# A change to a kernel

A Trainium2 kernel in Tile. Each change is traced through the code before it is run; then its result is given, and at the end why.

## The inputs

From the reference program:

~~~python
D_MODEL = 1024
BATCH = 1
SEQ = 256
DEPTH = 2
RMS_EPS = 1e-6
ROPE_THETA = 500000.0
SSD_HEAD_DIM = 64
SSD_D_INNER = D_MODEL
SSD_HEADS = SSD_D_INNER // SSD_HEAD_DIM
SSD_GROUPS = 4
SSD_D_STATE = 128
SSD_CONV = 4
SSD_CHUNK = 256
SSD_CONV_DIM = SSD_D_INNER + 2 * SSD_GROUPS * SSD_D_STATE
DIL_PAIRS = ((128, 1), (512, 4), (2048, 16))
DIL_HEAD_DIM = 64
DIL_HEADS_PER_GROUP = 8
DIL_HEADS = DIL_HEADS_PER_GROUP * len(DIL_PAIRS)
DIL_QKV = DIL_HEADS * DIL_HEAD_DIM
DIL_OUT = DIL_HEADS_PER_GROUP * DIL_HEAD_DIM
MOBA_HEAD_DIM = 64
MOBA_WIDTH = D_MODEL
MOBA_HEADS = MOBA_WIDTH // MOBA_HEAD_DIM
MOBA_BLOCK = 256
MOBA_TOPK = 3
MOBA_Q_CHUNK = 16
EVEN_IN_SIZES = (SSD_D_INNER, SSD_CONV_DIM, SSD_HEADS, DIL_QKV, DIL_QKV, DIL_QKV, DIL_OUT)
EVEN_IN = sum(EVEN_IN_SIZES)
EVEN_MIX = SSD_D_INNER + DIL_OUT
ODD_IN = 4 * MOBA_WIDTH
N_EVEN = (DEPTH + 1) // 2
N_ODD = DEPTH // 2
kernel_name = "hybrid_ssd_dilated_moba_trunk"
~~~

The reference program's inputs, by name, type and shape:

~~~text
x: float32 [1, 256, 1024]
even_norm_w: float32 [1, 1024]
even_w_in: float32 [1, 1024, 8208]
even_conv_w: float32 [1, 2048, 4]
even_conv_b: float32 [1, 2048]
even_dt_bias: float32 [1, 16]
even_a_log: float32 [1, 16]
even_d_skip: float32 [1, 16]
even_ssd_norm_w: float32 [1, 1024]
even_q_norm: float32 [1, 64]
even_k_norm: float32 [1, 64]
even_w_out: float32 [1, 1536, 1024]
odd_norm_w: float32 [1, 1024]
odd_w_in: float32 [1, 1024, 4096]
odd_q_norm: float32 [1, 64]
odd_k_norm: float32 [1, 64]
odd_w_out: float32 [1, 1024, 1024]
~~~

## The kernel

This version passes the check below. Parts that the changes do not touch are left out, as marked.

~~~python
import heapq
from collections import deque
from contextlib import ExitStack, contextmanager
import numpy as np
import concourse.bass as bass
import concourse.tile as tile
from concourse import mybir
from concourse._compat import with_exitstack
F32 = mybir.dt.float32
F32R = mybir.dt.float32r
AF = mybir.ActivationFunctionType
ALU = mybir.AluOpType
AX = mybir.AxisListType
PSUM = bass.MemoryType.PSUM
DRAM = bass.MemoryType.DRAM
D = 1024
S = 256
P = 128
NT = 2
KD = D // P
EPS = 1e-6
NSH = 16
NEV = 8208
Z0, XS0, B0, C0, DT0, Q0, K0, V0, G0 = 0, 1024, 2048, 2560, 3072, 3088, 4624, 6160, 7696
M_G0, M_G1, M_G2, M_CB, TRI, IDN, ROPE = 0, 384, 512, 640, 1024, 1280, 1408
NCONST = ROPE + 4 * 32
R_SSD, R_CB, R_QK, R_CW, R_DTB = 0, 8, 24, 28, 92
NROWS = 93
NWARM = 11
FIRST = 3
NK2, NP384, NRAW, NW, AHEAD = 15, 18, 3, 3, 2
ORDER0 = "q2 v0 k01_0 B C xs1 xs0 z1 dt q01_0 z0 v1 k2 k01_1 v2 q01_1 g".split()
ORDER1 = "q0 k0 v0 g0 q1 k1 v1 g1".split()
PARTS0, PARTS1 = ((0, 8), (8, 4)), ((0, 4), (4, 4))
def weight_tiles():
    def tok(w, cols, k0=0, nk=KD):
        return [(w, k0 + h, 4, 512, cols) for h in range(0, nk, 4)]
    def fm(w, c, n=512):
        return [(w, 0, 8, 256, [(c + h, 256)]) for h in range(0, n, 256)]
    i0, i1, o0, o1 = "even_w_in", "odd_w_in", "even_w_out", "odd_w_out"
    out = lambda w, parts: [t for k0, n in parts for c in range(2) for t in tok(w, [(512 * c, 512)], k0, n)]
    l0 = {"B": fm(i0, B0), "C": fm(i0, C0), "g": fm(i0, G0), "dt": []}
    for h in range(2):
        l0[f"xs{h}"], l0[f"z{h}"] = fm(i0, XS0 + 512 * h), fm(i0, Z0 + 512 * h)
    for n, b in (("q", Q0), ("k", K0)):
        l0[f"{n}2"] = tok(i0, [(b + 1024, 512)])
        for h in range(2):
            l0[f"{n}01_{h}"] = tok(i0, [(b + 256 * h, 256), (b + 512 + 256 * h, 256)])
    for g in range(3):
        l0[f"v{g}"] = tok(i0, [(V0 + 512 * g, 512)])
    l1 = {f"{n}{c}": tok(i1, [(1024 * j + 512 * c, 512)]) for j, n in enumerate("qkv") for c in range(2)}
    l1 |= {f"g{c}": fm(i1, 3072 + 512 * c) for c in range(2)}
    return ([t for n in ORDER0 for t in l0[n]] + out(o0, PARTS0) + [t for n in ORDER1 for t in l1[n]] + out(o1, PARTS1))
def laid_out(arrays):
    out = np.empty((len(weight_tiles()), P, 2048), np.float32)
    for i, (name, k0, nk, _, cols) in enumerate(weight_tiles()):
        w = np.asarray(arrays[name])[0, P * k0:P * (k0 + nk)]
        w = np.concatenate([w[:, c:c + n] for c, n in cols], axis=1)
        out[i] = w.reshape(nk, P, -1).transpose(1, 0, 2).reshape(P, 2048)
    return out
class View:
    def __init__(self, tile_, ap):
        self.tile, self.ap = tile_, ap
    def _on(self, ap):
        return View(self.tile, ap)
    @property
    def shape(self):
        return self.ap.shape
    def __getitem__(self, key):
        return self._on(self.ap[key])
    def rearrange(self, s, **k):
        return self._on(self.ap.rearrange(s, **k))
    def bitcast(self, dt):
        return self._on(self.ap.bitcast(dt))
    def unsqueeze(self, a):
        return self._on(self.ap.unsqueeze(a))
    def to_broadcast(self, shape):
        return self._on(self.ap.to_broadcast(shape))
    def pattern(self, offset, ap):
        return self._on(bass.AP(self.ap.tensor, self.ap.offset + offset, ap))
    def region(self):
        t = self.tile
        if t.whole:
            return slice(0, 1), np.zeros(1, np.int64)
        (pitch, np_), free = self.ap.ap[0], self.ap.ap[1:]
        p0, e0 = divmod(self.ap.offset, t.pitch)
        idx = np.array([e0])
        for st, n in free:
            if st:
                idx = (idx[:, None] + st * np.arange(n)[None, :]).ravel()
        return slice(p0 // 32, (p0 + np_ - 1) // 32 + 1), idx
    def place(self):
        ap = self.ap
        if self.tile.tag.name == "scratch":
            return ap
        return bass.AP(self.tile.buffer(ap.dtype), ap.offset, ap.ap)
class LogicalTile:
    def __init__(self, tag, whole):
        self.tag, self.whole = tag, whole
        self.pitch = tag.pitch
        n = 1 if whole else self.pitch
        self.last = np.full((1 if whole else 4, n), -1, np.int64)
        self.readers = []
        self.seq = len(tag.tiles)
        tag.tiles.append(self)
        self.users = 0
        self.end = 0.0
        self.slot = None
    def buffer(self, dt):
        return self.tag.buffer(self.slot, dt)
class Tag:
    def __init__(self, name, bufs):
        self.name, self.bufs, self.tiles = name, bufs, []
        self.next = 0
        self.free = [(0.0, i) for i in range(len(bufs))]
        self.views = {}
        self.pitch = bufs[0].shape[-1] if len(bufs[0].shape) == 2 else None
    def buffer(self, i, dt):
        if (i, dt) not in self.views:
            b = self.bufs[i]
            self.views[i, dt] = (b if b.dtype == dt else b.bitcast(dt)).tensor
        return self.views[i, dt]
class Op:
    __slots__ = ("engine", "method", "args", "kw", "preds", "succs", "tiles", "cost", "done", "prio", "left",
                 "ready", "start", "end", "seq", "lanes", "shape", "group")
class Recorder:
    def __init__(self, plan, name):
        self._plan, self._name = plan, name
    def __getattr__(self, method):
        return lambda *args, **kw: self._plan.record(self._name, method, args, kw)
def free_size(ap):
    n = 1
    for d in ap.shape[1:]:
        n *= d
    return n
class Plan:
    ENGINES = ("pe", "act", "dve", "pool", "sp")
    DMA_RATE = 330.0
    DMA_LATENCY = 2500.0
    LATENCY = {"pe": 110.0, "act": 60.0, "dve": 60.0, "pool": 110.0, "sp": 80.0}
    GAP = 12.0
    SWITCH = 150.0
    HOLD = 0.0
    def __init__(self, nc, sbuf, psum):
        self.nc, self.sbuf, self.psum = nc, sbuf, psum
        self.ops, self.tags, self.groups = [], {}, []
        self.delay, self.earliest = 0, 0.0
        for e in self.ENGINES:
            setattr(self, e, Recorder(self, e))
    def tag(self, name, bufs, n, dt, space):
        if name not in self.tags:
            pool = {"sb": self.sbuf, "ps": self.psum}[space]
            self.tags[name] = Tag(name, [pool.tile([128, n], dt, name=f"{name}_{i}") for i in range(bufs)])
        return self.tags[name]
    def tile(self, shape, name, bufs=1, n=None, dt=F32, space="sb"):
        size = 1
        for d in shape[1:]:
            size *= d
        tag = self.tag(name, bufs, n or size, dt, space)
        t = LogicalTile(tag, space == "ps")
        v = View(t, tag.bufs[0][:shape[0], :size])
        if len(shape) == 3:
            v = v.rearrange("p (a b) -> p a b", a=shape[1])
        elif len(shape) == 4:
            v = v.rearrange("p (a b c) -> p a b c", a=shape[1], b=shape[2])
        return v
    def scratch(self, ap):
        tag = Tag("scratch", [ap])
        return View(LogicalTile(tag, True), ap)
    @contextmanager
    def group(self):
        first = len(self.ops)
        yield
        self.groups.append([op.seq for op in self.ops[first:] if op.engine == "pe"])
    @contextmanager
    def later(self, n):
        self.delay += n
        yield
        self.delay -= n
    @contextmanager
    def not_before(self, ns):
        self.earliest = ns
        yield
        self.earliest = 0.0
    def record(self, engine, method, args, kw):
        op = Op()
        op.engine, op.method, op.args, op.kw = engine, method, args, kw
# ... lines 188 to 190 left out
        op.group = None
        outs = [args[0]] + ([kw["accum_out"]] if kw.get("accum_out") is not None else [])
        if method == "tensor_tensor_reduce":
            outs.append(args[7])
        ins = [a for a in list(args[1:]) + [v for k, v in kw.items() if k != "accum_out"]
               if isinstance(a, View) and not any(a is o for o in outs)]
        preds, tiles = set(), []
        for v in ins:
            self.touch(op, v, False, preds, tiles)
        for v in outs:
            if isinstance(v, View):
                self.touch(op, v, True, preds, tiles)
        preds.discard(-1)
        preds.discard(op.seq)
        op.preds, op.tiles, op.succs = preds, tiles, []
        for t in tiles:
            t.users += 1
        op.cost, op.done = self.price(op, outs, ins)
        self.ops.append(op)
    def touch(self, op, v, write, preds, tiles):
        t = v.tile
# ... lines 212 to 218 left out
        mask = np.zeros(t.last.shape, bool)
        mask[q, idx] = True
# ... lines 221 to 253 left out
        views = list(ins) + list(outs)
# ... lines 255 to 302 left out
        todo, now, order = len(ops), 0.0, []
# ... lines 304 to 410 left out
        for tag, tiles in need.items():
# ... lines 412 to 420 left out
    def take(self, tiles):
        for t in sorted({t for t in tiles if t.slot is None}, key=lambda t: t.seq):
            if t.tag.name == "scratch":
                continue
            f = min(t.tag.free)
            t.tag.free.remove(f)
            t.slot = f[1]
    def emit(self, tc):
        order = self.order()
        eng = {"pe": self.nc.tensor, "act": self.nc.scalar, "dve": self.nc.vector, "pool": self.nc.gpsimd,
               "sp": self.nc.sync}
        real = lambda a: a.place() if isinstance(a, View) else a
        with tc.manual_schedule():
            for op in order:
                getattr(eng[op.engine], op.method)(*[real(a) for a in op.args],
                                                   **{k: real(v) for k, v in op.kw.items()})
def host_constants():
    c = np.zeros((P, NCONST), np.float32)
    p = np.arange(P)[:, None]
    j = np.arange(S)[None, :]
    def blocks(valid):
        lo = valid(p, j[:, :P])
        hi = valid(p + P, j)
        return np.concatenate([lo, hi], axis=1)
# ... lines 445 to 469 left out
def trunk_kernel(ctx: ExitStack, tc: tile.TileContext, x, tiles_host, dtw_host, norms, xt_host, params, bparams, consts, causal_mask, out):
    nc = tc.nc
    pool = ctx.enter_context(tc.tile_pool(name="sb", bufs=1))
    dram = ctx.enter_context(tc.tile_pool(name="dr", bufs=1, space=DRAM))
    psum = ctx.enter_context(tc.tile_pool(name="ps", bufs=1, space=PSUM))
    plan = Plan(nc, pool, psum)
    pe, act, dve, gps, sp = plan.pe, plan.act, plan.dve, plan.pool, plan.sp
    count = [0]
    def sb(shape, dt=F32, tag=None, bufs=1, name=None):
        count[0] += 1
        return plan.tile(shape, tag or f"{name}_{count[0]}", bufs, dt=dt)
    def k2():
        return sb([P, 512], tag="k2", bufs=NK2)
    def p384():
        return sb([P, 384], tag="p", bufs=NP384)
    def pst(tag, shape=(P, 512)):
        tag, bufs = ("acc", 3) if tag == "acc" else ("x", 5)
        return plan.tile(shape, tag, bufs, n=512, space="ps")
    heads8 = lambda v: v.rearrange("p (h e) -> p h e", h=8)
    two = lambda v: v.rearrange("p (f s) -> p f s", f=2)
# ... lines 490 to 493 left out
        _, _, nk, n, _ = specs[i]
# ... lines 495 to 498 left out
        for size in pieces:
# ... lines 500 to 507 left out
        for size in pieces:
# ... lines 509 to 513 left out
    def weights():
        i = wpos[0]
        wpos[0] += 1
        while len(wq) < min(i + AHEAD + 1, len(specs)):
            load_split()
        return wq[i]
# ... lines 520 to 528 left out
    def load_x(t):
        for h in range(2):
            xt[t, h] = k2()
            sp.dma_start(xt[t, h], xv[:, t, 512 * h:512 * h + 512])
    def rstd_pow(dst, src, scale, eps=None):
        gps.tensor_scalar(dst, src, scale, EPS if eps is None else eps, ALU.mult, ALU.add)
        gps.tensor_tensor(dst, dst, nhalf[:, :src.shape[-1]], ALU.pow)
    class Rows:
        def __init__(self, of):
            self.of, self.r, self.eps = of, [None] * NT, [None] * NT
    ncol = sb([P, 2 * KD], name="ncol")
    all1 = sb([P, P], name="all1")
    def rms(t, rows):
        ssq = sb([P, 2], tag="ssqx", bufs=2)
        for h in range(2):
            act.activation(k2(), xt[t, h], AF.Square, accum_out=ssq[:, h:h + 1])
        r = sb([P, 3], tag="rx", bufs=4)
        dve.tensor_tensor(r[:, 0:1], ssq[:, 0:1], ssq[:, 1:2], ALU.add)
        rstd_pow(r[:, 1:2], r[:, 0:1], 1.0 / D)
        dve.tensor_scalar(r[:, 2:3], r[:, 0:1], EPS / D, EPS * EPS, ALU.mult, ALU.add)
        rows.r[t], rows.eps[t] = r[:, 1:2], r[:, 2:3]
    def along_tokens(cols):
        n = len(cols)
        d = sb([P, 512], tag="k2", bufs=NK2)
        for i, c in enumerate(cols):
            dve.tensor_scalar(d[:, P * i:P * i + P], ident, c, None, ALU.mult)
        rp = pst("s")
        pe.matmul(rp[:, :P * n], all1, d[:, :P * n], start=True, stop=True)
        return rp
    def split_scaled(hi, lo, src, col):
        act.activation(hi, src, AF.Copy, scale=col)
        dve.scalar_tensor_tensor(lo, src, col, hi.bitcast(F32), ALU.mult, ALU.subtract)
    def enter(t, h, layer):
        tp = pst("t", (P, 4, P))
        for i in range(4):
            pe.transpose(tp[:, i, :], xt[t, h][:, P * i:P * i + P], ident)
        for i in range(4):
            k, ts_ = 4 * h + i, slice(P * t, P * t + P)
            split_scaled(xh[:, k, ts_], xl[:, k, ts_], tp[:, i, :], ncol[:, KD * layer + k:KD * layer + k + 1])
    def mm3(acc, a, b, first, last):
        pe.matmul(acc, a[0], b[0], start=first, stop=False)
        pe.matmul(acc, a[0], b[1], start=False, stop=False)
        pe.matmul(acc, a[1], b[0], start=False, stop=last)
    blocks = lambda v: v.rearrange("p (i b) -> p b i", b=2)
    def proj_tok(rows_of, t_first=False, perm=False):
        accs = [pst("acc") for _ in range(NT)]
        w = {}
# ... lines 576 to 589 left out
    def proj_fm():
        acc = pst("acc", (P, 2, S))
        wh, wl = weights()
        for f in range(2):
            fs = slice(P * f, P * f + P)
            for k in range(KD):
                first, last = k == 0, k == KD - 1
                pe.matmul(acc[:, f, :], wh[:, k, fs], xh[:, k, :], start=first, stop=False)
                pe.matmul(acc[:, f, :], wh[:, k, fs], xl[:, k, :], start=False, stop=False)
                pe.matmul(acc[:, f, :], wl[:, k, fs], xh[:, k, :], start=False, stop=last)
        return acc
    def silu_fm(scale=None):
        acc = proj_fm()
        if scale is not None:
            a = two(k2())
            dve.tensor_tensor(a, acc, scale.unsqueeze(1).to_broadcast([P, 2, S]), ALU.mult)
            acc = a
        th = two(k2())
        act.activation(th, acc, AF.Tanh, scale=0.5)
        g = two(k2())
        dve.scalar_tensor_tensor(g, th, 1.0, acc, ALU.add, ALU.mult)
        return g
    def split(src):
        hi, lo = (sb([P, S], F32R, tag="mix", bufs=24) for _ in range(2))
        act.copy(hi, src)
        dve.tensor_tensor(lo, src, hi.bitcast(F32), ALU.subtract)
        return hi, lo
    def out_proj(mix, parts, finish, by_column=(), halves=False):
        accs, half_accs, nk = {}, [], len(mix)
        for k0, n in parts:
            w = {}
            last = k0 + n == nk
            def run(t, c, k, cols=slice(0, 512)):
                h, l = mix[k]
                ts_ = slice(P * t, P * t + P)
                wh, wl = w[c, (k - k0) // 4]
                kk = (k - k0) % 4
                mm3(accs[t, c], (h[:, ts_], l[:, ts_]), (wh[:, kk, cols], wl[:, kk, cols]), k == 0, k == nk - 1)
            def run_halves(k, hf):
                accs[NT - 1, 1] = half_accs[hf]
                run(NT - 1, 1, k, slice(256 * hf, 256 * hf + 256))
            if not last:
                for c in range(2):
                    for i in range(n // 4):
                        w[c, i] = weights()
                        for t in range(NT):
                            split_up = halves and (t, c) == (NT - 1, 1)
                            if k0 + i == 0:
                                if split_up:
                                    half_accs += [pst("o", (P, 256)) for _ in range(2)]
                                else:
                                    accs[t, c] = pst("o" if (t, c) == (1, 1) else "acc")
                            for k in range(k0 + 4 * i, k0 + 4 * i + 4):
                                if split_up:
# ... lines 644 to 647 left out
            else:
# ... lines 649 to 657 left out
                for hf in range(2 if halves else 0):
                    for k in range(k0, nk):
                        run_halves(k, hf)
                    finish(NT - 1, 1, half_accs[hf], hf)
    state, done, posts = {}, set(), []
    def settle():
        for item in list(posts):
            name, deps, fn = item
            if item in posts and deps <= done:
                posts.remove(item)
                fn()
                done.add(name)
                settle()
    def run_steps(steps, order, after=lambda i: None):
        for i, n in enumerate(order):
            fn = steps[n]
            fn()
            done.add(n)
            after(i)
            settle()
        assert not posts
# ... lines 679 to 682 left out
    nw4 = sb([P, 8], name="nw4")
    dcol = sb([P, 8], name="dcol")
    rope = []
    cmask = cst[:, M_G0:M_G0 + 384]
    ones = cst[:, TRI + P:TRI + P + 1]
    tri = cst[:, TRI:TRI + P]
    full1 = cst[:, TRI + P:TRI + 2 * P]
    def small_params():
        rows = sb([NROWS, P], name="rows")
        sp.dma_start(rows, params)
        sp.dma_start(cst[:, ROPE:], consts[:, ROPE:])
        sp.dma_start(bp, bass.AP(bparams.tensor, bparams.offset, [[0, P], [1, 160]]))
        tp = pst("t")
        pe.transpose(tp[:, :NROWS], rows, ident[:NROWS, :NROWS])
        dve.tensor_copy(pc, tp[:, :NROWS])
# ... lines 698 to 703 left out
        dv = bp[:, 16:32].rearrange("p (b h) -> p b h", h=2)
        dve.tensor_copy(dcol[0:64, :], dv[0:64, :, 0])
        dve.tensor_copy(dcol[64:128, :], dv[64:128, :, 1])
        for i in range(4):
            tab = sb([P, 2, NT, 16], name=f"rope{i}")
            for j in range(2):
                c0 = ROPE + 64 * (i % 2) + 32 * j
                src = cst[:, c0:c0 + 32].rearrange("p (t c) -> p t c", t=NT)
                wsl = bp[:, 32 + 32 * i + 16 * j:48 + 32 * i + 16 * j]
                gps.tensor_tensor(tab[:, j], src, wsl.unsqueeze(1).to_broadcast([P, NT, 16]), ALU.mult)
            rope.append(tab)
    def dt_path():
        with plan.not_before(24000.0):
            sp.dma_start(flat(dtw), dtw_host)
        act.copy(dthl[:, :, 0:16], dtw)
        dve.tensor_tensor(dthl[:, :, 16:32], dtw, dthl[:, :, 0:16].bitcast(F32), ALU.subtract)
        negA = sb([P, 16], name="negA")
        act.activation(negA, bp[:, 0:16], AF.Exp)
        acc = pst("o")
        for k in range(KD):
            pe.matmul(acc[:32, :S], dthl[:, k, :], xh[:, k, :], start=k == 0, stop=False)
            pe.matmul(acc[:32, :S], dthl[:, k, :], xl[:, k, :], start=False, stop=k == KD - 1)
        dtf = sb([32, S], name="dtf")
        act.activation(dtf, acc[:32, :S], AF.Identity, bias=pc[0:32, R_DTB:R_DTB + 1])
        tp = pst("o", (P, NT, 256))
        for t in range(NT):
            pe.transpose(tp[:, t, 0:32], dtf[:, P * t:P * t + P], ident[:32, :32])
        u, au, e, s, s2, q = (sb([P, 32], name=n) for n in ("u", "au", "e", "sr", "s2", "qq"))
        ut = u.rearrange("p (t h) -> p t h", t=NT)
        dve.tensor_copy(ut, tp[:, :, 0:16])
        dve.tensor_tensor(ut, ut, tp[:, :, 16:32], ALU.add)
        dve.scalar_tensor_tensor(au, u, -1.0, u, ALU.mult, ALU.max)
        act.activation(e, au, AF.Exp, scale=-1.0)
        dve.tensor_scalar(s, e, 2.0, None, ALU.add)
        dve.reciprocal(s, s)
        dve.tensor_tensor(s, s, e, ALU.mult)
        dve.tensor_tensor(s2, s, s, ALU.mult)
        dve.tensor_scalar(q, s2, 1.0 / 17, None, ALU.mult)
        for c in (15, 13, 11, 9, 7, 5, 3):
            dve.scalar_tensor_tensor(q, q, 1.0 / c, s2, ALU.add, ALU.mult)
        dve.scalar_tensor_tensor(q, q, 1.0, s, ALU.add, ALU.mult)
        dve.tensor_scalar(u, u, 0.0, None, ALU.max)
        dt = sb([P, NT, 16], name="dt")
        dve.scalar_tensor_tensor(flat(dt), q, 2.0, u, ALU.mult, ALU.add)
        a = sb([P, NT, 16], name="a")
        dve.scalar_tensor_tensor(a, dt, -1.0, negA.unsqueeze(1).to_broadcast([P, NT, 16]), ALU.mult, ALU.mult)
        cp = pst("o")
        pe.matmul(cp[:, 0:16], tri, a[:, 0, :], start=True, stop=True)
        pe.matmul(cp[:, 16:32], full1, a[:, 0, :], start=True, stop=False)
        pe.matmul(cp[:, 16:32], tri, a[:, 1, :], start=False, stop=True)
        cs = sb([P, NT, 16], name="cs")
        ncs = sb([P, NT, 16], name="ncs")
        dve.tensor_copy(flat(cs), cp[:, :32])
        dve.tensor_scalar(ncs, cs, -1.0, None, ALU.mult)
        tp = pst("o")
        for t in range(NT):
            pe.transpose(tp[:16, P * t:P * t + P], cs[:, t, :], ident)
        csr = sb([16, S], name="csr")
        dve.tensor_copy(csr, tp[:16, :S])
        cd = plan.scratch(dram.tile([16, S], F32, name="cd", tag="cd"))
        sp.dma_start(cd, csr)
        state.update(dt=dt, ncs=ncs, cd=cd)
    def conv_block(i):
        acc = proj_fm()
        xc = two(k2())
        for f in range(2):
            b = 2 * i + f
            w = lambda k: pc[:, R_CW + 16 * k + b:R_CW + 16 * k + b + 1]
            act.activation(xc[:, f, :], acc[:, f, :], AF.Identity, bias=pc[:, R_CB + b:R_CB + b + 1], scale=w(3))
            for k in (2, 1, 0):
                d = 3 - k
                dve.scalar_tensor_tensor(xc[:, f, d:], acc[:, f, :S - d], w(k), xc[:, f, d:], ALU.mult, ALU.add)
        th = two(k2())
        outs = [p384() for _ in range(2)]
        act.activation(th, xc, AF.Tanh, scale=0.5)
        for f in range(2):
            dve.scalar_tensor_tensor(outs[f][:, :S], th[:, f, :], 1.0, xc[:, f, :], ALU.add, ALU.mult)
        return outs
    def conv_step(name, i):
        def fn():
            state[name] = conv_block(i) + conv_block(i + 1)
        return fn
    def cb():
        cbm = []
        for g in range(4):
            Bg, Cg = state["B"][g], state["C"][g]
            cp = pst("s")
            pe.matmul(cp[:, 0:256], Bg[:, 0:P], Cg[:, 0:S], start=True, stop=True)
            pe.matmul(cp[:, 256:384], Bg[:, P:S], Cg[:, P:S], start=True, stop=True)
            m = p384()
            dve.tensor_tensor(m, cp[:, :384], cst[:, M_CB:M_CB + 384], ALU.mult)
            cbm.append(m)
        state["cbm"] = cbm
    def xs_tok(hf):
        def fn():
            xs, dt = state[f"xs{hf}"], state["dt"]
            out = []
            for t in range(NT):
                tp = pst("t")
                for b in range(4):
                    pe.transpose(tp[:, P * b:P * b + P], xs[b][:, P * t:P * t + P], ident)
                xd = heads8(k2())
                dve.tensor_tensor(xd, heads8(tp), dt[:, t, 8 * hf:8 * hf + 8].unsqueeze(2).to_broadcast([P, 8, 64]),
                                  ALU.mult)
                out.append(xd)
            state[f"xdt{hf}"] = out
        return fn
    def z_step(hf):
        def fn():
            state[f"z{hf}"] = [silu_fm() for _ in range(2)]
        return fn
    def ssd(hf):
        def fn():
            xs, xdt, gates, ncs, cd = (state[n] for n in (f"xs{hf}", f"xdt{hf}", f"z{hf}", "ncs", "cd"))
            ysq = sb([P, NT, 2], name=f"ysq{hf}")
            sqs, ys = [], []
            for bb in range(4):
                b, gg = 4 * hf + bb, bb // 2
                g = 2 * hf + gg
                if bb % 2 == 0:
                    csb = sb([P, 4, S], tag="qkT", bufs=4)
                    sp.dma_start(csb, cd.pattern(4 * g * S, [[0, P], [S, 4], [1, S]]))
                ms = []
                for h in (2 * b, 2 * b + 1):
                    m = p384()
                    for sl, st in ((slice(0, 256), 0), (slice(256, 384), 1)):
                        dve.tensor_scalar(m[:, sl], csb[:, h % 4, P * st:], ncs[:, st, h:h + 1], 0.0, ALU.add, ALU.min)
                    act.activation(m, m, AF.Exp)
                    dve.tensor_tensor(m, m, state["cbm"][g], ALU.mult)
                    ms.append(m)
                yp = pst("s")
                with plan.group():
                  for st, (c0, n, l0) in enumerate(((0, 256, 0), (256, 128, 128))):
                    for j in range(2):
                        pe.matmul(yp[64 * j:64 * j + 64, l0:l0 + n], xdt[st][:, 2 * bb + j, :], ms[j][:, c0:c0 + n],
                                  start=st == 0, stop=st == 1)
                y = xs[bb][:, :S]
                dve.scalar_tensor_tensor(y, y, dcol[:, b:b + 1], yp[:, :S], ALU.mult, ALU.add)
                dve.tensor_tensor(y, y, gates[bb // 2][:, bb % 2, :], ALU.mult)
                sq = p384()[:, :S]
                act.activation(sq, y, AF.Square)
                sqs.append(sq)
                ys.append(y)
                if bb % 2:
                    dve.tensor_tensor(sq, sqs[bb - 1], sq, ALU.add)
                    qp = pst("o")
                    for t in range(NT):
                        pe.matmul(qp[:, t:t + 1], sq[:, P * t:P * t + P], ones, start=True, stop=True)
                    dve.tensor_copy(ysq[:, :, gg], qp[:, 0:2])
            rstd_pow(flat(ysq), flat(ysq), 1.0 / (256 * 16))
            ybc = two(along_tokens([ysq[:, t, gg:gg + 1] for gg in range(2) for t in range(NT)]))
            for bb in range(4):
                b = 4 * hf + bb
                y = ys[bb]
                dve.scalar_tensor_tensor(y, y, nw4[:, b:b + 1], ybc[:, bb // 2, :], ALU.mult, ALU.mult)
                state["mix", b] = split(y)
        return fn
    def qk_chunk(kind, rows, t_first=False, norm=slice(0, 0)):
        accs = proj_tok(rows, t_first)
        T = sb([P, 4, S], tag="qkT", bufs=4)
        tab, rs = rope[kind], []
        for t in range(NT):
            acc = accs[t]
            raw = heads8(k2())
            act.copy(flat(raw), acc)
            sq = heads8(k2())
            act.activation(flat(sq), acc, AF.Square)
            r = sb([P, 8], tag="rq", bufs=12)
            dve.tensor_reduce(r, sq, AX.X, ALU.add)
            rstd_pow(r, r, 1.0 / 64, rows.eps[t])
            rs.append(r)
            h = slice(0, 8) if kind % 2 else norm
            n = h.stop - h.start
            if n:
                dve.tensor_tensor(raw[:, h, :], raw[:, h, :], r[:, h].unsqueeze(2).to_broadcast([P, n, 64]), ALU.mult)
            t1 = sb([P, 8, 16], tag="t1", bufs=2)
            t2 = sb([P, 8, 16], tag="t2", bufs=2)
            dve.tensor_tensor(t1, raw[:, :, 0:16], tab[:, 0, t, :].unsqueeze(1).to_broadcast([P, 8, 16]), ALU.mult)
            pitch = raw.ap.ap[0][0]
            swapped = raw.pattern(8, [[pitch, P], [64, 8], [-8, 2], [1, 8]])
            dve.tensor_tensor(t2.rearrange("p h (i e) -> p h i e", i=2), swapped,
                              tab[:, 1, t, :].rearrange("p (i e) -> p i e", i=2).unsqueeze(1).to_broadcast([P, 8, 2, 8]),
                              ALU.mult)
            dve.tensor_tensor(raw[:, :, 0:16], t1, t2, ALU.add)
            tp = pst("t", (P, 4, P))
            for i in range(4):
                pe.transpose(tp[:, i, :], flat(raw)[:, P * i:P * i + P], ident)
            act.activation(T[:, :, P * t:P * t + P], tp, AF.Copy, scale=qkcol[:, kind:kind + 1])
        return T, rs
    TILES = ((0, slice(0, 128)), (1, slice(128, 384)))
    BLOCKS = ((0, slice(0, 128)), (1, slice(128, 256)))
    def scores(q, k, j, mask, stats, dilated=False):
        (qT, qr), (kT, _) = q, k
        sps, pts = [pst("s") for _ in range(2)], [p384() for _ in range(2)]
        parts = BLOCKS if dilated else TILES
        with plan.group():
            for t, sl in parts:
                for i in range(2):
                    a, b = (v[64 * i:64 * i + 64, j // 2, :] for v in (qT, kT))
                    if dilated:
                        pe.matmul(sps[i][:, sl], blocks(a)[:, t], blocks(b)[:, t], start=True, stop=True)
                    else:
                        pe.matmul(sps[i][:, sl], a[:, P * t:P * t + P], b[:, 0:P * t + P], start=True, stop=True)
        for i in range(2):
            for t, sl in parts:
                mn, den = stats[i][t]
                dve.tensor_tensor_reduce(pts[i][:, sl], sps[i][:, sl], mask[:, 0:128] if dilated else mask[:, sl],
                                         1.0 if dilated else qr[t][:, j + i:j + i + 1], 3e38, ALU.add, ALU.min, mn)
                act.activation(pts[i][:, sl], pts[i][:, sl], AF.Exp, bias=mn, scale=-1.0, accum_out=den)
        return pts
    def p_transposed(pt, c, dilated=False):
        n = 2 if dilated else 3
        for t, sl in BLOCKS if dilated else TILES:
            dve.tensor_scalar(pt[:, sl], pt[:, sl], c[t], 0.5, ALU.mult, ALU.mult)
        tp = pst("t")
        for i in range(n):
            pe.transpose(tp[:, P * i:P * i + P], pt[:, P * i:P * i + P], ident)
        pT = p384()
        act.copy(pT[:, :P * n], tp[:, :P * n])
        return pT
    def pv(op, pTs, vs, first, last, dilated=False):
        for kt, (c0, n, l0) in enumerate(((0, 128, 0), (128, 128, 0)) if dilated else ((0, 256, 0), (256, 128, 128))):
            for j in range(2):
                o = op[64 * j:64 * j + 64, :]
                o = blocks(o)[:, kt] if dilated else o[:, l0:l0 + n]
                pe.matmul(o, vs[j][kt], pTs[j][:, c0:c0 + n], start=first and kt == 0, stop=last and kt == 1)
    def v_chunk(rows, perm=False):
        accs = proj_tok(rows, perm=perm)
        vt = []
        for t in range(NT):
            v = heads8(k2())
            if rows.r[t] is None:
                act.copy(flat(v), accs[t])
            else:
                act.activation(flat(v), accs[t], AF.Copy, scale=rows.r[t])
            vt.append(v)
        return vt
    def gate_out(op, g2):
        o = p384()[:, :S]
        dve.tensor_tensor(o, op, g2, ALU.mult)
        return split(o)
    masks = {0: cst[:, M_G0:M_G0 + 384]}
    masks[1], masks[2] = (cst[:, m:m + 128] for m in (M_G1, M_G2))
    pts, s0, sd, coef = {}, {}, {}, {}
    for hf in range(2):
        s0[hf] = sb([P, NT, 8], name=f"s0{hf}")
        sd[hf] = [sb([P, 2, 8], name=f"s{g}{hf}") for g in (1, 2)]
    def slot_scores(g, pr, q, k, j):
        hf, c = pr // 2, 2 * (pr % 2)
        st = s0[hf] if g == 0 else sd[hf][g - 1]
        views = [[(st[:, t, c + i:c + i + 1], st[:, t, 4 + c + i:5 + c + i]) for t in range(2)] for i in range(2)]
        pts[g, pr] = scores(q, k, j, masks[g], views, g > 0)
    def merge(hf):
        def fn():
            tok = plan.scratch(dram.tile([S, 8], F32, name=f"tok{hf}", tag=f"tok{hf}"))
            blk = plan.scratch(dram.tile([S, 8], F32, name=f"blk{hf}", tag=f"blk{hf}"))
            mine = sb([P, 2, 8], name=f"mine{hf}")
            theirs = {"tok": sb([P, NT, 8], name=f"in_tok{hf}"), "blk": sb([P, 2, 8], name=f"in_blk{hf}")}
            sp.dma_start(tok.pattern(0, [[8, P], [8 * P, NT], [1, 8]]), s0[hf])
            sp.dma_start(theirs["blk"], tok.pattern(0, [[16, P], [8, 2], [1, 8]]))
            a, b = sd[hf]
            dve.tensor_tensor(mine[:, :, 0:4], a[:, :, 0:4], b[:, :, 0:4], ALU.min)
            e = [sb([P, 2, 4], name=f"e{g}{hf}") for g in range(2)]
            t = sb([P, 2, 4], name=f"t{hf}")
            for g in range(2):
                dve.tensor_tensor(e[g], mine[:, :, 0:4], sd[hf][g][:, :, 0:4], ALU.subtract)
                act.activation(e[g], e[g], AF.Exp)
            dve.tensor_tensor(mine[:, :, 4:8], e[0], a[:, :, 4:8], ALU.mult)
            dve.tensor_tensor(t, e[1], b[:, :, 4:8], ALU.mult)
            dve.tensor_tensor(mine[:, :, 4:8], mine[:, :, 4:8], t, ALU.add)
            sp.dma_start(blk.pattern(0, [[16, P], [8, 2], [1, 8]]), mine)
            sp.dma_start(theirs["tok"], blk.pattern(0, [[8, P], [8 * P, NT], [1, 8]]))
            for side, own in (("tok", s0[hf]), ("blk", mine)):
                ot = theirs[side]
                m, eo, et, z = (sb([P, 2, 4], name=f"{n}{side}{hf}") for n in ("m", "eo", "et", "z"))
                dve.tensor_tensor(m, own[:, :, 0:4], ot[:, :, 0:4], ALU.min)
                for x_, y_ in ((eo, own), (et, ot)):
                    dve.tensor_tensor(x_, m, y_[:, :, 0:4], ALU.subtract)
                    act.activation(x_, x_, AF.Exp)
                dve.tensor_tensor(z, eo, own[:, :, 4:8], ALU.mult)
                dve.tensor_tensor(et, et, ot[:, :, 4:8], ALU.mult)
                dve.tensor_tensor(z, z, et, ALU.add)
                dve.reciprocal(z, z)
                dve.tensor_tensor(eo, eo, z, ALU.mult)
                if side == "tok":
                    coef[0, hf] = eo
                else:
                    for g in range(2):
                        dve.tensor_tensor(e[g], e[g], eo, ALU.mult)
                        coef[g + 1, hf] = e[g]
        return fn
    def dil_pair(pr):
        def fn():
            op = pst("o")
            todo = []
            for g in range(3):
                cf, c = coef[g, pr // 2], 2 * (pr % 2)
                pTs = [p_transposed(pts[g, pr][j], [cf[:, t, c + j:c + j + 1] for t in range(2)], g > 0)
                       for j in range(2)]
                vs = [[state[f"v{g}"][t][:, 2 * pr + j, :] for t in range(NT)] for j in range(2)]
                todo.append((pTs, vs, g == 0, g == 2, g > 0))
            with plan.group():
                for args in todo:
                    pv(op[:, :S], *args)
            o = p384()[:, :S]
            act.copy(o, op[:, :S])
            state["o", pr] = o
        return fn
    def dil_gate(pr):
        def fn():
            o = state["o", pr]
            dve.tensor_tensor(o, o, state["g"][pr // 2][:, pr % 2, :], ALU.mult)
            state["mix", 8 + pr] = split(o)
        return fn
    def qk_step(name, kind, **kw):
        def fn():
            state[name] = qk_chunk(kind, now["x"], **kw)
        return fn
    def v_step(name, perm=False):
        def fn():
            state[name] = v_chunk(now["x"], perm)
        return fn
    def g_step(name):
        def fn():
            state[name] = [silu_fm(now["scale"]) for _ in range(2)]
        return fn
    def scores01(s):
        def fn():
            for pr in range(2):
                for g in range(2):
                    slot_scores(g, 2 * s + pr, state[f"q01_{s}"], state[f"k01_{s}"], 4 * g + 2 * pr)
        return fn
    def scores2(s):
        def fn():
            for pr in (2 * s, 2 * s + 1):
                slot_scores(2, pr, state["q2"], state["k2"], 2 * pr)
        return fn
    steps0 = {
        "B": conv_step("B", 4),
        "C": conv_step("C", 6),
        "xs0": conv_step("xs0", 0),
        "xs1": conv_step("xs1", 2),
        "z0": z_step(0),
        "z1": z_step(1),
        "q01_0": qk_step("q01_0", 0, norm=slice(4, 8)),
        "k01_0": qk_step("k01_0", 1),
        "q01_1": qk_step("q01_1", 0, norm=slice(4, 8)),
        "k01_1": qk_step("k01_1", 1),
        "q2": qk_step("q2", 0, norm=slice(0, 8)),
        "k2": qk_step("k2", 1),
        "v0": v_step("v0"),
        "v1": v_step("v1", True),
        "v2": v_step("v2", True),
        "g": g_step("g"),
        "dt": dt_path,
    }
    steps1 = {}
    for c in range(2):
# ... lines 1062 to 1064 left out
        steps1[f"g{c}"] = g_step(f"G{c}")
    warm = k2()
    dve.memset(warm, 0.0)
    wp = pst("o")
    for _ in range(NWARM):
        pe.matmul(wp[:, 0:128], warm[:, 0:128], warm[:, 0:128], start=True, stop=True)
    dve.memset(all1, 1.0)
    act.activation(k2()[:, :8], nhalf, AF.Copy, scale=1.0)
    sp.dma_start(ncol, norms)
    xf = [two(k2()) for _ in range(4)]
    entry = [tuple(sb([P, S], F32R, tag="mix", bufs=24) for _ in range(2)) for _ in range(KD)]
    def load_xf(j):
        sp.dma_start(flat(xf[j]), xt_host[j])
        for f in range(2):
            k = 2 * j + f
            split_scaled(*entry[k], xf[j][:, f, :], ncol[:, k:k + 1])
# ... lines 1081 to 1083 left out
    load_split([lambda: load_xf(3)])
    sp.dma_start(ident, consts[:, IDN:IDN + P])
    first, normal = Rows(lambda k: entry[k]), Rows(lambda k: (xh[:, k, :], xl[:, k, :]))
    with plan.later(60):
# ... lines 1088 to 1093 left out
    with plan.later(120):
        for t in range(NT):
            rms(t, first)
    now = {"x": first, "scale": None}
    def normalise():
        rp = along_tokens(first.r)
        for j in range(4):
            for f in range(2):
                k = 2 * j + f
                dve.scalar_tensor_tensor(xf[j][:, f, :], xf[j][:, f, :], ncol[:, k:k + 1], rp[:, :S], ALU.mult, ALU.mult)
            hs = xh[:, 2 * j:2 * j + 2, :]
            act.copy(hs, xf[j])
            dve.tensor_tensor(xl[:, 2 * j:2 * j + 2, :], xf[j], hs.bitcast(F32), ALU.subtract)
    def switch(n):
        if n == FIRST - 2:
            normalise()
            with plan.not_before(21000.0):
                sp.dma_start(cst[:, :IDN], consts[:, :IDN])
        if n == FIRST - 1:
            now["x"] = normal
    both = lambda n: {f"{n}0", f"{n}1"}
    posts += [
# ... lines 1116 to 1120 left out
        ("s01_0", {"q01_0", "k01_0"}, scores01(0)),
        ("s2_0", {"q2", "k2"}, scores2(0)),
        ("m0", {"s01_0", "s2_0"}, merge(0)),
        ("pair0", {"m0", "v0", "v1", "v2"}, dil_pair(0)),
# ... lines 1125 to 1130 left out
    ] + [(f"gate{i}", {f"pair{i}", "g"}, dil_gate(i)) for i in range(4)
    ]
    run_steps(steps0, ORDER0, switch)
    for t in range(NT):
        load_x(t)
    later = Rows(lambda k: (xh[:, k, :], xl[:, k, :]))
    def add_x(t, c, acc):
        dve.tensor_tensor(xt[t, c], xt[t, c], acc, ALU.add)
        enter(t, c, 1)
        if c == 1:
            rms(t, later)
    out_proj([state["mix", k] for k in range(12)], PARTS0, add_x, (0, 1))
    rp = along_tokens(later.r)
    scale = k2()[:, :S]
    act.copy(scale, rp[:, :S])
    now.update(x=later, scale=scale)
    done.clear()
    pts1 = {}
    sp.dma_start(cmask, causal_mask)
    def scores1(c):
        def fn():
            for j in range(0, 8, 2):
                st = sb([P, 3, 2, 2], tag="st", bufs=8)
                pt = scores(state[f"Q{c}"], state[f"K{c}"], j, cmask, [[(st[:, 0, i, t:t + 1], st[:, 1, i, t:t + 1]) for t in range(NT)] for i in range(2)])
                dve.reciprocal(st[:, 2], st[:, 1])
                pts1[8 * c + j] = (pt, st)
        return fn
    def pairs1(c):
        def fn():
            for j in range(0, 8, 2):
                pt, st = pts1[8 * c + j]
                pTs = [p_transposed(pt[i], [st[:, 2, i, t:t + 1] for t in range(NT)]) for i in range(2)]
                op = pst("o")
                with plan.group():
                  pv(op[:, :S], pTs, [[state[f"V{c}"][t][:, j + i, :] for t in range(NT)] for i in range(2)], True, True)
                state["mix1", 4 * c + j // 2] = gate_out(op[:, :S], state[f"G{c}"][j // 4][:, (j // 2) % 2, :])
        return fn
    for c in range(2):
        posts += [(f"s{c}", {f"q{c}", f"k{c}"}, scores1(c)), (f"pairs{c}", {f"s{c}", f"v{c}", f"g{c}"}, pairs1(c))]
    run_steps(steps1, ORDER1)
    ov = out[0].rearrange("(t p) d -> p t d", p=P)
    def store(t, c, acc, half=None):
        for h in range(2) if half is None else (half,):
            sl = slice(256 * h, 256 * h + 256)
            dve.tensor_tensor(xt[t, c][:, sl], xt[t, c][:, sl], acc[:, sl] if half is None else acc, ALU.add)
            sp.dma_start(ov[:, t, 512 * c + 256 * h:512 * c + 256 * h + 256], xt[t, c][:, sl])
    out_proj([state["mix1", k] for k in range(8)], PARTS1, store, (1,), True)
    plan.emit(tc)
_WEIGHTS = ['even_w_in', 'even_w_out', 'odd_w_in', 'odd_w_out']
def kernel(**inputs):
    import concourse.bacc as _bacc
    from concourse.bass_utils import run_bass_kernel_spmd as _run
    nc = _bacc.Bacc("TRN2", target_bir_lowering=False, num_devices=1)
    given = {"x": np.ascontiguousarray(inputs["x"]), "tiles": laid_out(inputs)}
    dtw = np.asarray(inputs["even_w_in"])[0, :, DT0:DT0 + 16]
# ... lines 1186 to 1201 left out
    for name, a in given.items():
        arrays[f"in_{name}_dram"] = a
        args.append(nc.dram_tensor(f"in_{name}_dram", a.shape, mybir.dt.from_np(a.dtype), kind="ExternalInput").ap())
    args.append(nc.dram_tensor("out_0_dram", (1, S, D), F32, kind="ExternalOutput").ap())
# ... lines 1206 to 1210 left out
~~~

## The check

Each version is built for the chip and then run in the instruction-level simulator with its race detector on. The run must end, and the outputs must be finite and agree with the reference within bounds. A version can fail by a data race, a semaphore race, a deadlock, NaN or inf, wrong values, a read of memory that it has not written, or a refusal by the build. The simulator fills memory that was never written with NaN and refuses most reads of bytes that still belong to an earlier tile. Tile gives a tile its slot at its first write; tiles of one tag take their slots in the order in which the code first writes them, while other ready work may be reordered; a deadlock over slots is found when the kernel is built. The race detector takes semaphore waits and drains, with what follows from them, as order. Queue order serves between TensorE's matmuls and transposes, except in the row-tile case below; on another engine it does not order a compute instruction's write after an earlier compute instruction's read, whatever the distance. It also counts as data races, when nothing orders them, two engines on one PSUM bank and 32-partition quadrant, reads included; two matmuls from different row tiles of one tiling mode into one bank and quadrant; and two Pool instructions in which different Q7 cores both read or both write the same 16 partitions, the cores being counted from each operand's start partition. A wait on an engine's compute instruction covers its earlier compute instructions. Most reads of SBUF or PSUM bytes last written under another tensor's name are refused, padding included.

## Change 1, to the kernel above

~~~diff
--- before.py
+++ after.py
@@ -28,6 +28,7 @@
 NROWS = 93
 NWARM = 11
 FIRST = 3
+PAIRS = 2
 NK2, NP384, NRAW, NW, AHEAD = 15, 18, 3, 3, 2
 ORDER0 = "q2 v0 k01_0 B C xs1 xs0 z1 dt q01_0 z0 v1 k2 k01_1 v2 q01_1 g".split()
 ORDER1 = "q0 k0 v0 g0 q1 k1 v1 g1".split()
@@ -817,39 +818,40 @@
             xs, xdt, gates, ncs, cd = (state[n] for n in (f"xs{hf}", f"xdt{hf}", f"z{hf}", "ncs", "cd"))
             ysq = sb([P, NT, 2], name=f"ysq{hf}")
             sqs, ys = [], []
-            for bb in range(4):
-                b, gg = 4 * hf + bb, bb // 2
+            for gg in range(2):
                 g = 2 * hf + gg
-                if bb % 2 == 0:
-                    csb = sb([P, 4, S], tag="qkT", bufs=4)
-                    sp.dma_start(csb, cd.pattern(4 * g * S, [[0, P], [S, 4], [1, S]]))
+                csb = sb([P, 4, S], tag="qkT", bufs=4)
+                sp.dma_start(csb, cd.pattern(4 * g * S, [[0, P], [S, 4], [1, S]]))
                 ms = []
-                for h in (2 * b, 2 * b + 1):
+                for h in range(4 * g, 4 * g + 4):
                     m = p384()
                     for sl, st in ((slice(0, 256), 0), (slice(256, 384), 1)):
                         dve.tensor_scalar(m[:, sl], csb[:, h % 4, P * st:], ncs[:, st, h:h + 1], 0.0, ALU.add, ALU.min)
                     act.activation(m, m, AF.Exp)
                     dve.tensor_tensor(m, m, state["cbm"][g], ALU.mult)
                     ms.append(m)
-                yp = pst("s")
+                yp = two(pst("s"))
                 with plan.group():
-                  for st, (c0, n, l0) in enumerate(((0, 256, 0), (256, 128, 128))):
-                    for j in range(2):
-                        pe.matmul(yp[64 * j:64 * j + 64, l0:l0 + n], xdt[st][:, 2 * bb + j, :], ms[j][:, c0:c0 + n],
-                                  start=st == 0, stop=st == 1)
-                y = xs[bb][:, :S]
-                dve.scalar_tensor_tensor(y, y, dcol[:, b:b + 1], yp[:, :S], ALU.mult, ALU.add)
-                dve.tensor_tensor(y, y, gates[bb // 2][:, bb % 2, :], ALU.mult)
-                sq = p384()[:, :S]
-                act.activation(sq, y, AF.Square)
-                sqs.append(sq)
-                ys.append(y)
-                if bb % 2:
-                    dve.tensor_tensor(sq, sqs[bb - 1], sq, ALU.add)
-                    qp = pst("o")
-                    for t in range(NT):
-                        pe.matmul(qp[:, t:t + 1], sq[:, P * t:P * t + P], ones, start=True, stop=True)
-                    dve.tensor_copy(ysq[:, :, gg], qp[:, 0:2])
+                    for i in range(2):
+                        for st, (c0, n, l0) in enumerate(((0, 256, 0), (256, 128, 128))):
+                            for j in range(2):
+                                pe.matmul(yp[64 * j:64 * j + 64, i, l0:l0 + n], xdt[st][:, 4 * gg + 2 * i + j, :],
+                                          ms[2 * i + j][:, c0:c0 + n], start=st == 0, stop=st == 1)
+                for i in range(2):
+                    bb = 2 * gg + i
+                    b = 4 * hf + bb
+                    y = xs[bb][:, :S]
+                    dve.scalar_tensor_tensor(y, y, dcol[:, b:b + 1], yp[:, i, :], ALU.mult, ALU.add)
+                    dve.tensor_tensor(y, y, gates[bb // 2][:, bb % 2, :], ALU.mult)
+                    sq = p384()[:, :S]
+                    act.activation(sq, y, AF.Square)
+                    sqs.append(sq)
+                    ys.append(y)
+                dve.tensor_tensor(sq, sqs[bb - 1], sq, ALU.add)
+                qp = pst("o")
+                for t in range(NT):
+                    pe.matmul(qp[:, t:t + 1], sq[:, P * t:P * t + P], ones, start=True, stop=True)
+                dve.tensor_copy(ysq[:, :, gg], qp[:, 0:2])
             rstd_pow(flat(ysq), flat(ysq), 1.0 / (256 * 16))
             ybc = two(along_tokens([ysq[:, t, gg:gg + 1] for gg in range(2) for t in range(NT)]))
             for bb in range(4):
@@ -892,25 +894,32 @@
         return T, rs
     TILES = ((0, slice(0, 128)), (1, slice(128, 384)))
     BLOCKS = ((0, slice(0, 128)), (1, slice(128, 256)))
-    def scores(q, k, j, mask, stats, dilated=False):
-        (qT, qr), (kT, _) = q, k
-        sps, pts = [pst("s") for _ in range(2)], [p384() for _ in range(2)]
-        parts = BLOCKS if dilated else TILES
+    def scores(todo):
+        banks = []
+        for *_, dilated in todo:
+            if dilated:
+                bank = pst("s")
+                banks.append([bank[:, S * i:S * i + S] for i in range(2)])
+            else:
+                banks.append([pst("s") for _ in range(2)])
+        out = [[p384() for _ in range(2)] for _ in todo]
         with plan.group():
-            for t, sl in parts:
-                for i in range(2):
-                    a, b = (v[64 * i:64 * i + 64, j // 2, :] for v in (qT, kT))
-                    if dilated:
-                        pe.matmul(sps[i][:, sl], blocks(a)[:, t], blocks(b)[:, t], start=True, stop=True)
-                    else:
-                        pe.matmul(sps[i][:, sl], a[:, P * t:P * t + P], b[:, 0:P * t + P], start=True, stop=True)
-        for i in range(2):
-            for t, sl in parts:
-                mn, den = stats[i][t]
-                dve.tensor_tensor_reduce(pts[i][:, sl], sps[i][:, sl], mask[:, 0:128] if dilated else mask[:, sl],
-                                         1.0 if dilated else qr[t][:, j + i:j + i + 1], 3e38, ALU.add, ALU.min, mn)
-                act.activation(pts[i][:, sl], pts[i][:, sl], AF.Exp, bias=mn, scale=-1.0, accum_out=den)
-        return pts
+            for ((qT, _), (kT, _), j, _, _, dilated), sps in zip(todo, banks):
+                for t, sl in BLOCKS if dilated else TILES:
+                    for i in range(2):
+                        a, b = (v[64 * i:64 * i + 64, j // 2, :] for v in (qT, kT))
+                        if dilated:
+                            pe.matmul(sps[i][:, sl], blocks(a)[:, t], blocks(b)[:, t], start=True, stop=True)
+                        else:
+                            pe.matmul(sps[i][:, sl], a[:, P * t:P * t + P], b[:, 0:P * t + P], start=True, stop=True)
+        for ((_, qr), _, j, mask, stats, dilated), sps, pts in zip(todo, banks, out):
+            for i in range(2):
+                for t, sl in BLOCKS if dilated else TILES:
+                    mn, den = stats[i][t]
+                    dve.tensor_tensor_reduce(pts[i][:, sl], sps[i][:, sl], mask[:, 0:128] if dilated else mask[:, sl],
+                                             1.0 if dilated else qr[t][:, j + i:j + i + 1], 3e38, ALU.add, ALU.min, mn)
+                    act.activation(pts[i][:, sl], pts[i][:, sl], AF.Exp, bias=mn, scale=-1.0, accum_out=den)
+        return out
     def p_transposed(pt, c, dilated=False):
         n = 2 if dilated else 3
         for t, sl in BLOCKS if dilated else TILES:
@@ -952,7 +961,7 @@
         hf, c = pr // 2, 2 * (pr % 2)
         st = s0[hf] if g == 0 else sd[hf][g - 1]
         views = [[(st[:, t, c + i:c + i + 1], st[:, t, 4 + c + i:5 + c + i]) for t in range(2)] for i in range(2)]
-        pts[g, pr] = scores(q, k, j, masks[g], views, g > 0)
+        return q, k, j, masks[g], views, g > 0
     def merge(hf):
         def fn():
             tok = plan.scratch(dram.tile([S, 8], F32, name=f"tok{hf}", tag=f"tok{hf}"))
@@ -1030,13 +1039,14 @@
     def scores01(s):
         def fn():
             for pr in range(2):
-                for g in range(2):
-                    slot_scores(g, 2 * s + pr, state[f"q01_{s}"], state[f"k01_{s}"], 4 * g + 2 * pr)
+                got = scores([slot_scores(g, 2 * s + pr, state[f"q01_{s}"], state[f"k01_{s}"], 4 * g + 2 * pr) for g in range(2)])
+                pts[0, 2 * s + pr], pts[1, 2 * s + pr] = got
         return fn
     def scores2(s):
         def fn():
-            for pr in (2 * s, 2 * s + 1):
-                slot_scores(2, pr, state["q2"], state["k2"], 2 * pr)
+            prs = (2 * s, 2 * s + 1)
+            for pr, pt in zip(prs, scores([slot_scores(2, pr, state["q2"], state["k2"], 2 * pr) for pr in prs])):
+                pts[2, pr] = pt
         return fn
     steps0 = {
         "B": conv_step("B", 4),
@@ -1149,11 +1159,16 @@
     sp.dma_start(cmask, causal_mask)
     def scores1(c):
         def fn():
-            for j in range(0, 8, 2):
-                st = sb([P, 3, 2, 2], tag="st", bufs=8)
-                pt = scores(state[f"Q{c}"], state[f"K{c}"], j, cmask, [[(st[:, 0, i, t:t + 1], st[:, 1, i, t:t + 1]) for t in range(NT)] for i in range(2)])
-                dve.reciprocal(st[:, 2], st[:, 1])
-                pts1[8 * c + j] = (pt, st)
+            for j0 in range(0, 8, 2 * PAIRS):
+                todo, sts = [], []
+                for j in range(j0, j0 + 2 * PAIRS, 2):
+                    st = sb([P, 3, 2, 2], tag="st", bufs=8)
+                    views = [[(st[:, 0, i, t:t + 1], st[:, 1, i, t:t + 1]) for t in range(NT)] for i in range(2)]
+                    todo.append((state[f"Q{c}"], state[f"K{c}"], j, cmask, views, False))
+                    sts.append(st)
+                for (_, _, j, *_), st, pt in zip(todo, sts, scores(todo)):
+                    dve.reciprocal(st[:, 2], st[:, 1])
+                    pts1[8 * c + j] = (pt, st)
         return fn
     def pairs1(c):
         def fn():
~~~

### Trace

1. The hunks, in order.
- `PAIRS = 2`: a constant, used only in `scores1`.
- `ssd`: the loop runs over `gg`. Four `m` tiles of tag "p" are written before the matmuls, `yp = two(pst("s"))` holds two blocks in one PSUM tile of tag "x", and the indices into `xdt` and `ms` change.
- `scores`: it takes a list `todo`. A dilated item gets one `pst("s")` tile cut into two halves of S = 256 columns, and a plain item gets two tiles. All matmuls go into one `plan.group()`.
- `slot_scores`: returns its arguments instead of calling `scores`.
- `scores01`: one call per `pr`, with g = 0 (plain) and g = 1 (dilated).
- `scores2`: one call with two dilated items.
- `scores1`: two plain items per call, tag "st", four "x" tiles.

2. `ssd`, indices. For hf = 0, gg = 0: g = 0, h = 0..3, and `csb[:, h % 4, ...]` reads rows 0..3 of the DMA at offset 0. For hf = 0, gg = 1: g = 1, h = 4..7, offset `4 * g * S` = 1024. For hf = 1, gg = 1: g = 3, h = 12..15, offset 3072, ending at 4096 = 16 × 256, the size of `cd`. The old head index was `2 * bb + j`. With bb = 2gg + i this is 4gg + 2i + j, which is the new expression and reaches at most 7 of 8 heads. `ms[2 * i + j]` is head 4g + 2i + j = 2b + j, since b = 4hf + 2gg + i. After the `i` loop `bb` = 2gg + 1, so `sqs[bb - 1]` is the even block's square and `sq` is the odd block's, as before.

3. `ssd`, the shared bank. Can the start flag of i = 1 spoil the sum of i = 0? `yp` is [128, 2, 256] fp32, 2 KiB per partition, one bank. The order on TensorE:
- i = 0, st = 0: j = 0 writes partitions 0–63, j = 1 writes partitions 64–127, columns 0–255, start.
- i = 0, st = 1: columns 128–255, accumulate, stop.
- i = 1, st = 0: columns 256–511, start.
- i = 1, st = 1: columns 384–511, accumulate.

The Trainium skill, "PSUM — Partial Sum Buffer", states that a first matmul clears only the written-bits, over its bank and the quadrants it writes, and that matmuls complete in program order. With `for i in range(2)` outermost, group i = 0 is finished before i = 1 clears anything, and its data stay in place. The j = 1 start touches quadrants 2–3 only and leaves j = 0's bits alone. The operands `xdt[st][:, ..., :]` and `ms[...]` all start at partition 0 and span 128 rows, so all eight matmuls use the same row tile. The only readers are the two `dve.scalar_tensor_tensor`, each with one PSUM input, on one engine. All 512 columns are written before they are read. This holds provided the group is emitted in recorded order; `order` is left out.

4. `scores`, which bank each matmul writes. `qT` is `T = sb([P, 4, S], tag="qkT")`. The operand line is `a, b = (v[64 * i:64 * i + 64, j // 2, :] for v in (qT, kT))`. For i = 0 both operands start at partition 0, and for i = 1 at partition 64, each with K = 64. The Trainium skill, "TensorE: Matmul & The Clock Gate", states that the row of the tile position follows the operands' start partition, and that matmuls on distinct row groups run concurrently. So i = 0 and i = 1 are two row tiles of one tiling mode, K = 64 and M = 128. The old line `sps = [pst("s") for _ in range(2)]` gave each row tile its own tile. The new dilated branch is `bank = pst("s")` followed by `bank[:, S * i:S * i + S]`: i = 0 gets columns 0–255 and i = 1 gets columns 256–511 of one [128, 512] fp32 buffer, a single bank.

5. The dilated loop by hand, for `scores2(0)`, pr = 0, j = 0, one bank X:
- t = 0, i = 0: rows 0–63, output X columns 0–127, partitions 0–127.
- t = 0, i = 1: rows 64–127, output X columns 256–383, partitions 0–127.
- t = 1, i = 0: rows 0–63, X columns 128–255.
- t = 1, i = 1: rows 64–127, X columns 384–511.

`blocks(a)[:, t]` has 128 columns, so every output covers all four quadrants. The second item, pr = 1, j = 2, repeats the pattern in a second bank. In `scores01(0)`, pr = 0, g = 1 has j = 4 and the same four writes. The last trips, `scores01(1)` and `scores2(1)`, do likewise.

6. Does anything order the i = 0 and i = 1 matmuls? They follow each other inside `with plan.group():`, with no reader between them, because every `tensor_tensor_reduce` is recorded after the group. `LogicalTile(tag, space == "ps")` marks a PSUM tile as whole, so the plan may see a write-after-write edge. That edge sets the emission order only: `emit` issues plain `nc.tensor.matmul` calls, and no printed line attaches a semaphore wait or a drain between them. The byte ranges are disjoint, and two TensorE instructions on one bank receive queue order only. The check does not accept queue order across row tiles of one tiling mode and counts two matmuls from different row tiles of one tiling mode into one bank and quadrant, when nothing orders them, as a data race. The Trainium skill, "PSUM — Partial Sum Buffer", states that different row tiles cannot use one bank at the same time and that measured cases raised a collision error. Reordering within the group would not separate them: both row tiles must write bank X. This is a PSUM bank conflict on every dilated item.

7. Values in the dilated bank, the race set aside. Each matmul has `start=True, stop=True`, so nothing accumulates. The reduce reads `sps[i][:, sl]`, the same columns that were written. No wrong value or unwritten read arises here.

8. Plain items. `banks.append([pst("s") for _ in range(2)])` keeps one tile per row tile, and tiles live in the same group occupy different buffers of tag "x". Columns 0–127 and 128–383 fit in 512. The unpacking `(_, qr), _, j, mask, stats, dilated` matches the six-element tuples from `slot_scores` and `scores1`.

9. Slots. Tag "x" has 5 buffers. A group needs 3 in `scores01`, 2 in `scores2`, 4 in `scores1` and 1 in `ssd`, each at most 5. In `scores1` the trips are j0 = 0 (j = 0, 2) and j0 = 4 (j = 4, 6). The long-lived "o" tiles also map to "x", but `out_proj` releases its accumulators through `add_x` before layer 1's scores need them. Tag "st" still takes 4 tiles per c, 8 in total against `bufs=8`. Tag "p" has 18 buffers, and `ssd` now holds four `m` tiles at once instead of two, beside 4 `cbm`, the `xs` tiles and pending score tiles. Whether that peak fits depends on `order` and `fits`, which are left out. No new tag is created, so SBUF and PSUM totals are unchanged.

10. Weighing. The indices in `ssd` match the old ones, and its shared bank is closed by `for i in range(2)` being outermost. A stall over tag "p" at build time is possible, but the printed lines do not show one. The conflict of step 6 occurs on every schedule, at the first dilated group of layer 0, from `scores01(0)` or `scores2(0)`. The forecast is a data race: matmuls from row tiles 0 and 64 writing one PSUM bank through `bank[:, S * i:S * i + S]`.

Verdict before the run: it fails with a data race (chance of passing: 4 in 100).

### Result

The version failed with a data race.

~~~text
PsumBankConflict: PSUM bank conflict (core 0): PE WRITE(x_0_97) and the earlier PE WRITE(x_0_97) both use PSUM bank 0, partitions 0-31, and nothing orders them: the earlier instruction is PE instruction #893 and engine PE is only synchronized with PE instructions through #872. PSUM collision: two Tensor Engine matmuls from different row tiles (stationary operands at SBUF partitions 0 and 64, tiling mode 64x128) write the same PSUM bank quadrant (partitions 0-127 and 0-127) without ordering. The PE array runs different row tiles of one tiling mode concurrently; on trn2 this is NRT error 1004 (PSUM_COLLISION) at 4 or more fp32 columns per matmul and silently wrong sums at 1-2 columns.
Prior Instruction I-1606 :  PE Matmult out=[dt.float32@x_0_97_set:[[512, 128], [1, 128]]] in=[dt.float32@qkT_1_150_set+512:[[1024, 64], [2, 128]], dt.float32@qkT_2_151_set+512:[[1024, 64], [2, 128]]] start_tensor_calc=True stop_tensor_calc=True tile_size=(64, 128) tile_position=(0, 0) 
Current Instruction I-1607 :  PE Matmult out=[dt.float32@x_0_97_set+256:[[512, 128], [1, 128]]] in=[dt.float32@qkT_1_150_set+66048:[[1024, 64], [2, 128]], dt.float32@qkT_2_151_set+66048:[[1024, 64], [2, 128]]] start_tensor_calc=True stop_tensor_calc=True tile_size=(64, 128) tile_position=(64, 0) 
~~~

## Trying a fix

Step 6 found this fault. Both writes of x_0_97, I-1606 at row 0 and I-1607 (+256) at row 64, are the halves from `bank[:, S * i:S * i + S]`. Each row tile needs its own bank; two dilated items may share that pair by halves.

~~~diff
--- before.py
+++ after.py
@@ -896,9 +896,12 @@
     BLOCKS = ((0, slice(0, 128)), (1, slice(128, 256)))
     def scores(todo):
-        banks = []
+        banks, pair = [], None
         for *_, dilated in todo:
-            if dilated:
-                bank = pst("s")
-                banks.append([bank[:, S * i:S * i + S] for i in range(2)])
+            if dilated and pair:
+                banks.append([v[:, S:2 * S] for v in pair])
+                pair = None
+            elif dilated:
+                pair = [pst("s") for _ in range(2)]
+                banks.append([v[:, :S] for v in pair])
             else:
                 banks.append([pst("s") for _ in range(2)])
~~~

Index i now selects the bank, so within one group rows 0 and 64 never write one bank. In `scores2` the second item fills columns 256 to 511 of the same two tiles, each under one row tile, and nothing accumulates. `scores01` rises from three "x" tiles to four of five, as many as `scores1` takes. The remaining risk is the left-out scheduler: a stall over "x" or "p", or a later race hidden until now. A pass is likelier than not. Chance of passing: 83 in 100.

The patched version passed the check.

The pass confirms that separate banks for row tiles 0 and 64 remove the conflict; the patched version was not run on a chip. The patch cures the fault and adds no wait. `scores2` keeps two "x" tiles, each shared by two dilated items. It gives up the single bank per dilated item in `scores01`, where g = 1 again takes two tiles. The stall over "x" or "p" named as a risk above did not appear.

## Why change 1 failed

The deciding rule comes from the message and from the page cited in step 6: different row tiles of one tiling mode must not write one bank and quadrant unordered, even at disjoint columns. The operand line also stands in the passing kernel, where `sps` held two `pst("s")` tiles, one per `i`. A chip would be harmed: at 128 fp32 columns per matmul, the message and that page give error 1004 (not run on a chip).

The trace in hindsight. Steps 4 to 6 decided it, and they hold. Both operands carry an offset whose j // 2 is 2, which fits `scores01` with g = 1, pr = 0, j = 4. Steps 3, 6 and 9 leaned on the left-out `order`, and step 9 also on `fits`. The failing version was built, so tag "p" did not stall it, and the patched version keeps the same `ssd`, whose shared bank the simulator accepted.

To carry over. When a change packs several matmul outputs into one PSUM tile, check the start partition of each matmul's operands: outputs from different row tiles of one tiling mode, such as partitions 0 and 64 with K = 64, that touch the same 32-partition quadrant need separate banks, or a wait or an explicit drain between them, even at disjoint columns. Outputs of one row tile may share a bank under TensorE queue order, provided no start flag clears the written-bits of a sum still open in that bank and quadrant.
